# A change to a kernel

A Trainium2 kernel in Tile. Each change is traced through the code before it is run; then its result is given, and at the end why.

## The inputs

From the reference program:

~~~python
D_MODEL = 1024
BATCH = 1
SEQ = 256
DEPTH = 2
HEAD_DIM = 64
BLOCK = 128
A_HEADS = 8
A_KV = 2
WINDOW = 128
B_HEADS = 8
B_KV = 2
GRID_W = 64
C_WIDTH = 512
C_GROUPS = 4
C_GROUP_DIM = C_WIDTH // C_GROUPS
CHUNK = 128
N_BRANCH = 3
BRANCH_WIDTH = 512
ROPE_THETA = 10000.0
MEM_LEN = 256
X_HEADS = 4
X_HEAD_DIM = 128
X_WIDTH = X_HEADS * X_HEAD_DIM
D_FF = 2816
CONV_W = 3
ALPHA = (2 * DEPTH) ** 0.25
BETA = (8 * DEPTH) ** -0.25
LN_EPS = 1e-5
RMS_EPS = 1e-6
A_Q_W = A_HEADS * HEAD_DIM
A_KV_W = A_KV * HEAD_DIM
B_Q_W = B_HEADS * HEAD_DIM
B_KV_W = B_KV * HEAD_DIM
IN_SIZES = (A_Q_W, A_KV_W, A_KV_W, B_Q_W, B_KV_W, B_KV_W, 2 * C_WIDTH, N_BRANCH * D_MODEL)
D_IN = sum(IN_SIZES)
DEPTH_2 = 1
D_RNN = 1344
LRU_BLOCKS = 4
LRU_BLOCK_W = D_RNN // LRU_BLOCKS
CONV_W_2 = 4
LRU_C = 8.0
N_HEADS = 16
N_KV_GROUPS = 4
HEADS_PER_GROUP = N_HEADS // N_KV_GROUPS
CMP_BLOCK = 32
CMP_STRIDE = 16
SEL_BLOCK = 64
N_SELECT = 16
WINDOW_2 = 512
PHI_HIDDEN = 256
Q_BLOCK = 32
NEG_INF = -1e30
def setup_inputs(seed=0):
    out = dict(first_inputs(seed))
    for name, value in second_inputs(seed + 1).items():
        if name != "x":
            out[name + "_2"] = value
    return out
def setup_inputs(seed=0):
    import zlib
    import numpy as np
    out = dict(_drawn_inputs(seed))
    spreads = {}
    factors = {'b_gate': 4.512,
     'a_sink': 8.0,
     'b_q_gain': 8.0,
     'b_k_gain': 8.0,
     'c_ln_g': 8.0,
     'c_ln_b': 8.0,
     'c_bs': 8.0,
     'f_conv_b': 4.917,
     'gate_a_b_2': 8.0,
     'gate_x_b_2': 4.832,
     'phi_k_pe_2': 8.0,
     'phi_v_pe_2': 3.718,
     'q_norm_2': 8.0,
     'kc_norm_2': 8.0,
     'ks_norm_2': 8.0,
     'kw_norm_2': 8.0,
     'rel_bias_2': 2.701}
    for name, (base, spread) in spreads.items():
        noise = np.random.default_rng([zlib.crc32(name.encode()), seed]).standard_normal(out[name].shape)
        drawn = base * np.exp(spread * noise) if base else spread * noise
        out[name] = __import__('jax').numpy.asarray(drawn.astype(out[name].dtype))
    for name, factor in factors.items():
        out[name] = (out[name] * factor).astype(out[name].dtype)
    return out
~~~

## The kernel

This version passes the check below. Parts that the changes do not touch are left out, as marked.

~~~python
import math
from contextlib import ExitStack
from functools import partial
from itertools import chain
import numpy as np
import concourse.bass as bass
import concourse.tile as tile
from concourse import mybir
from concourse.masks import make_identity
F32 = mybir.dt.float32
F32R = mybir.dt.float32r
I32 = mybir.dt.int32
# ... lines 13 to 18 left out
DFF = 2816
NFF = DFF // 128
DRNN = 1344
RT = 12
RW = 112
ALPHA = (2 * L1) ** 0.25
LN_EPS = 1e-5
RMS_EPS = 1e-6
NEG = -1e30
MAGIC = 0x5F3759DF
LRU_ORDER = [("u", 0), ("g", 0), ("b", 0), ("u", 1), ("g", 1), ("b", 1), ("u", 2), ("g", 2), ("b", 2), ("u", 3),
             ("g", 3), ("b", 3)]
NSA = (6,) * 4 + (2, 3) * 6, 4, 2
ATT = (2,) * 8 + (1, 2) * 4, 4, 2
CROSS = (1,) * 4, 2, 1
# ... lines 34 to 39 stand in the diff
    t = w.reshape(k // kw, kw, n // nw, nw).transpose(2, 0, 1, 3).reshape(-1, kw, nw)
    c = t.shape[0] // per
    return np.ascontiguousarray(t.reshape(c, per, kw, nw).transpose(0, 2, 1, 3).reshape(c, kw, per * nw))
def pack_b(w):
    k, n = w.shape
    t = w.reshape(k // 128, 128, n // 512, 512).transpose(2, 0, 1, 3).reshape(-1, 2, 128, 512)
    return np.ascontiguousarray(t.transpose(0, 2, 1, 3).reshape(-1, 128, 1024))
def feat(v, w=128):
    v = np.asarray(v)
    return np.moveaxis(v.reshape(v.shape[:-1] + (v.shape[-1] // w, w)), -1, 0)
def _bucket(d):
    d = np.maximum(d, 0)
    df = np.maximum(d.astype(np.float32), np.float32(1.0))
    large = 16 + (np.log(df / np.float32(16)) / np.float32(math.log(8.0)) * np.float32(16)).astype(np.int32)
    return np.where(d < 16, d, np.minimum(large, 31))
def layout(x):
# ... lines 56 to 61 left out
    o["memT"] = np.ascontiguousarray(f["mem"][0].T.reshape(8, 128, S).transpose(1, 0, 2))
    half = 32
    inv = 10000.0 ** (-np.arange(half, dtype=np.float32) * (2.0 / 64))
# ... lines 65 to 78 left out
    for l in range(L1):
        w = f["w_in"][l]
        o[f"qa{l}"] = pack_b(w[:, :512])
        o[f"kv{l}"] = pack_b(np.concatenate([w[:, 512:768], w[:, 1280:1536]], 1))
# ... lines 83 to 88 left out
        o[f"mix{l}"] = pack_b(f["w_mix_out"][l])
        o[f"wq{l}"] = pack_b(f["x_wq"][l])
        o[f"wk{l}"] = pack_a(f["x_wkv"][l][:, :512])
        o[f"wv{l}"] = pack_b(f["x_wkv"][l][:, 512:])
        o[f"wo{l}"] = pack_b(f["x_wo"][l])
        up = f["f_w_up"][l].reshape(D, 2, NFF, 128).transpose(0, 2, 1, 3).reshape(D, 2 * DFF)
        o[f"upb{l}"], o[f"up{l}"] = pack_b(up[:, :512]), pack_a(up[:, 512:])
        o[f"down{l}"] = pack_b(f["f_w_down"][l])
# ... lines 97 to 102 left out
        for n in (1, 2, 3):
            o[f"ln{n}_{l}"] = np.stack([f[f"ln{n}_g"][l], f[f"ln{n}_b"][l]])
    layout2(f, o)
    return o
def layout2(f, o):
# ... lines 108 to 110 left out
    ur, ug, q, kc, vc, ks, vs, kw, vw, gn, ga, gb = (w[:, i:j] for i, j in zip(cut[:-1], cut[1:]))
    o["ur"], o["ug"] = pack_a(ur, RW), pack_a(ug, RW)
    o["q2"] = pack_b(q)
    o["k2"] = pack_b(np.concatenate([ks, kw], 1))
# ... lines 115 to 118 left out
    for key, name in (("lga", "gate_a_w"), ("lgx", "gate_x_w")):
        o[key] = np.concatenate([pack_a(g[name][b], RW, RW, 9) for b in range(4)])
    o["pa"] = pack_a(g["proj_a"], 128, RW, 6)
    o["pb"] = pack_a(g["proj_b"])
    o["wo2"] = pack_b(g["w_out"])
    o["minb"], o["min"] = pack_b(g["w_mlp_in"][:, :512]), pack_a(g["w_mlp_in"][:, 512:])
    o["mout"] = pack_b(g["w_mlp_out"])
    for key, name in (("pk", "phi_k_w1"), ("pv", "phi_v_w1")):
        o[key] = np.ascontiguousarray(g[name].reshape(4, 4, 128, 256).transpose(0, 2, 1, 3).reshape(4, 128, 1024))
# ... lines 128 to 135 left out
    o["nmix"], o["nmlp"] = g["norm_mix"], g["norm_mlp"]
# ... lines 137 to 144 left out
class Stream:
    def __init__(self, tc, pool, dram, order, tick, ahead=2, raw=4, parts=4):
        self.tc, self.nc, self.pool, self.dram, self.order = tc, tc.nc, pool, dram, order
        self.after, self.until, self.tick = (), 0, tick
        self.place = {}
# ... lines 150 to 152 left out
        self.raws, self.hl = {}, {}
    def load(self, i):
        key, c = self.order[i]
        a = self.dram[key][c]
# ... lines 157 to 160 left out
    def cut(self, i):
        r, p, w = self.raws.pop(i)
        if self.order[i][0] in self.whole:
            self.hl[i] = r
            return
        h, l = self.place.pop(i, None) or [self.pool.tile([128, 1024], F32R, name=f"w{c}", bufs=self.parts)
                                           for c in "hl"]
        with ExitStack() as st:
            for ins in self.after if self.split < self.until else ():
                st.enter_context(self.tc.issue_after(ins.ins))
            self.nc.scalar.copy(h[:p, :w], r[:p, :w])
            self.last = self.nc.vector.tensor_sub(l[:p, :w], r[:p, :w], h[:p, :w].bitcast(F32))
        self.hl[i] = (h, l)
    def take(self, key, upto=None):
        i = self.n
        assert self.order[i][0] == key, (self.order[i], key)
        while self.split < min(upto or i + 1 + self.ahead, len(self.order)):
            while self.loaded < min(self.split + 1, len(self.order)):
                self.load(self.loaded)
                self.loaded += 1
            self.cut(self.split)
            self.split += 1
        while self.loaded < min(self.split + self.raw - 1, len(self.order)):
            self.load(self.loaded)
            self.loaded += 1
# ... lines 186 to 197 stand in the diff
    def __init__(self, ctx, tc, a, out, dbg=None):
        self.ctx, self.tc, self.nc, self.a, self.out, self.dbg = ctx, tc, tc.nc, a, out, dbg or {}
        nc = self.nc
        self.base = ctx.enter_context(tc.tile_pool(name="base", bufs=1))
        self.ps = ctx.enter_context(tc.tile_pool(name="ps", bufs=1, space=bass.MemoryType.PSUM))
        wpool = ctx.enter_context(tc.tile_pool(name="w", bufs=1))
        order = []
        def add(key, lo=0, hi=None):
            n = a[key].shape[0]
            order.extend((key, c) for c in range(lo, n if hi is None else hi))
        for l in range(L1):
            for key in ("kv", "qa", "v", "u", "qb"):
                add(f"{key}{l}")
            for b in (2, 0, 1):
                for n in range(4 * b, 4 * b + 4):
# ... lines 213 to 221 stand in the diff
                add("wk1", 0, 1)
            add(f"upb{l}")
            add(f"up{l}")
            add(f"down{l}")
            if l == 0:
                add("wk1", 1, 2)
        self.order2(add)
        self.now, self.due, self.back, self.prev = 0, [], [], None
        self.w = Stream(tc, wpool, a, order, self.tick)
        self.ident = self.base.tile([128, 128], F32, name="ident")
        make_identity(nc, self.ident)
        self.eps = self.base.tile([128, 2], F32, name="eps")
        nc.vector.memset(self.eps[:, 0:1], LN_EPS)
        nc.vector.memset(self.eps[:, 1:2], RMS_EPS)
    def order2(self, add):
        for key in ("q2", "k2", "v2", "cc", "gn"):
            add(key)
# ... lines 239 to 249 left out
        for key in ("ga", "pa", "gb", "pb", "wo2", "minb", "min", "mout"):
            add(key)
# ... lines 252 to 254 left out
    def k4(self, shape=(128, 1024)):
        return self.base.tile(list(shape), F32, name="k4", bufs=4)
    def k2(self, shape=(128, 512)):
        return self.base.tile(list(shape), F32, name="k2", bufs=5)
    def mm(self, shape=(128, 512)):
        return self.ps.tile(list(shape), F32, name="mm", bufs=4)
# ... lines 261 to 263 left out
        return self.ps.tile(list(shape), F32, name="sc", bufs=2)
    def tp(self, shape=(128, 4, 128)):
        return self.ps.tile(list(shape), F32, name="tp", bufs=2)
    def tick(self):
# ... lines 268 to 270 left out
        for _, fn in due:
            fn()
        for g in list(self.back):
            if next(g, self) is self:
                self.back.remove(g)
    def later(self, n, fn):
        self.due.append((self.now + n, fn))
    def spawn(self, g):
        if next(g, self) is not self:
            self.back.append(g)
    def wait(self):
        return self.tc.issue_after(self.w.last.ins)
    def settle(self):
        while self.due or self.back:
            self.tick()
    def rstd(self, pool, var, eps, n, scale=1.0):
# ... lines 287 to 292 left out
        for _ in range(3):
# ... lines 294 to 298 left out
    def split(self, h, l, src):
        self.nc.scalar.copy(h, src)
        self.nc.vector.tensor_sub(l, src, h.bitcast(F32))
    def fm(self):
        return (self.fmp.tile([128, 8, S], F32R, name="fmh", bufs=2),
                self.fmp.tile([128, 8, S], F32R, name="fml", bufs=2))
    def mm_a(self, ps, w, xs, nw=128, kw=128, t0=0, start=True, stop=True):
# ... lines 306 to 308 left out
        for k in range(n):
            c = slice((t0 + k) * nw, (t0 + k + 1) * nw)
            self.nc.tensor.matmul(ps, wh[:kw, c], xh[k], start=start and k == 0, stop=False)
            self.nc.tensor.matmul(ps, wh[:kw, c], xl[k], start=False, stop=False)
            self.nc.tensor.matmul(ps, wl[:kw, c], xh[k], start=False, stop=stop and k == n - 1)
    def mm_b(self, outs, ws, xs, kt, ts=(0, 1)):
        xh, xl = xs
        k0, k_all = kt
        for t in ts:
            r = slice(t * 128, t * 128 + 128)
            for i, (wh, wl) in enumerate(ws):
                for j in range(2):
                    k = k0 + 2 * i + j
                    c = slice(j * 512, j * 512 + 512)
                    self.nc.tensor.matmul(outs[t], xh[:, k, r], wh[:, c], start=k == 0, stop=False)
                    self.nc.tensor.matmul(outs[t], xh[:, k, r], wl[:, c], start=False, stop=False)
                    self.nc.tensor.matmul(outs[t], xl[:, k, r], wh[:, c], start=False, stop=k == k_all - 1)
    def proj_b(self, key, xs, kn=8):
        outs = [self.mm() for _ in range(2)]
        for i in range(kn // 2):
            self.mm_b(outs, [self.w.take(key)], xs, (2 * i, kn))
        return outs
    def proj_first(self, key, xs):
        xh, xl = xs
        outs = [self.mm() for _ in range(2)]
        ws = [self.w.take(key) for _ in range(4)]
        for t in range(2):
            r = slice(t * 128, t * 128 + 128)
            for low in range(2):
                for k in range(8):
                    wh, wl = (w[:, k % 2 * 512:k % 2 * 512 + 512] for w in ws[k // 2])
# ... lines 340 to 342 left out
                        self.nc.tensor.matmul(outs[t], xh[:, k, r], wh, start=k == 0, stop=False)
                        self.nc.tensor.matmul(outs[t], xh[:, k, r], wl, start=False, stop=False)
            yield outs
    def turn(self, outs, n, done):
        src = [self.k2() for _ in range(2)]
        for t in range(2):
            self.nc.scalar.copy(src[t], outs[t])
        def go():
            for i in range(2):
                ps = self.mm((128, 2, S))
                for j in range(2):
                    c = slice((2 * i + j) * 128, (2 * i + j) * 128 + 128)
                    for t in range(2):
# ... lines 356 to 381 stand in the diff
            self.prev = op(*args, **kw)
    def norm_fm(self, t, sq, scale, eps, first, second):
        nc = self.nc
        sd, v, w, y = (self.sm.tile([128, 1], F32, name=n, bufs=2) for n in ("n_sd", "n_v", "n_w", "n_y"))
        halves = [slice(half * 512, half * 512 + 512) for half in range(2)]
        v_, q = nc.vector, self.q
        first(halves[0])
        q(v_.tensor_scalar, v, sq[:, :1], sq[:, 1:], scale, op0=OP.add, op1=OP.mult)
        q(v_.tensor_scalar, w, v, *eps, op0=OP.add, **({} if eps[1] is None else {"op1": OP.add}))
        nc.scalar.activation(sd, w, AF.Sqrt)
        first(halves[1])
        q(v_.reciprocal, y, sd)
        q(v_.scalar_tensor_tensor, w, y, w, y, op0=OP.mult, op1=OP.mult)
        q(v_.tensor_scalar, w, w, -0.5, 1.5, op0=OP.mult, op1=OP.add)
        q(v_.tensor_mul, y, y, w)
        return [second(y, c) for c in halves]
    def to_fm(self, t, halves, dst):
        nc = self.nc
        ts = slice(t * 128, t * 128 + 128)
        tps = []
        for src in halves:
            tp = self.tp()
            for k in range(4):
                nc.tensor.transpose(tp[:, k], src[:, k * 128:k * 128 + 128], self.ident)
            tps.append(tp)
        for half in range(2):
            ks = slice(half * 4, half * 4 + 4)
            a = nc.scalar.copy(dst[0][:, ks, ts], tps[half])
        for half in range(2):
# ... lines 411 to 420 stand in the diff
            if lead:
                lead()
            first = self.proj_first(key, dst)
            for t in range(2):
                with self.tc.high_priority():
# ... lines 426 to 432 stand in the diff
            nc.sync.dma_start(lnp[i], self.a[key][i][None].to_broadcast([128, D]))
        ss, sq = (self.sm.tile([128, 2, 2], F32, name=f"ln_{n}", bufs=2) for n in ("s", "q"))
        m0, mu, d = (self.sm.tile([128, 2, 1], F32, name=f"ln_{n}", bufs=2) for n in ("m0", "mu", "d"))
        def add(t, half, out):
            c = slice(half * 512, half * 512 + 512)
            nc.vector.scalar_tensor_tensor(x[:, t, c], x[:, t, c], ALPHA, out, op0=OP.mult, op1=OP.add,
                                           accum_out=ss[:, t, half:half + 1])
            if not half:
                nc.vector.tensor_scalar(m0[:, t], ss[:, t, :1], -1.0 / 512, None, op0=OP.mult)
            nc.scalar.activation(self.k2(), x[:, t, c], AF.Square, bias=m0[:, t], accum_out=sq[:, t, half:half + 1])
        def norm(t):
            def first(c):
                self.q(nc.vector.scalar_tensor_tensor, x[:, t, c], x[:, t, c], mu[:, t], lnp[0][:, c], op0=OP.subtract,
                       op1=OP.mult)
            def second(r, c):
                self.q(nc.vector.scalar_tensor_tensor, x[:, t, c], x[:, t, c], r, lnp[1][:, c], op0=OP.mult,
                       op1=OP.add)
                return x[:, t, c]
            self.q(nc.vector.tensor_scalar, mu[:, t], ss[:, t, :1], ss[:, t, 1:], 1.0 / D, op0=OP.add, op1=OP.mult)
            self.q(nc.vector.tensor_scalar, d[:, t], mu[:, t], m0[:, t], None, op0=OP.add)
# ... lines 453 to 459 stand in the diff
        for i in range(4):
            nc.tensor.transpose(tp[:, i], src[:, i * 128:i * 128 + 128], self.ident)
        c = slice(lo, lo + 4), slice(t * 128, t * 128 + 128)
        parts = []
        for j in range(2):
            r, o = slice(j * 64, j * 64 + 64), slice(64 - j * 64, 128 - j * 64)
            h, l = q[j][r, c[0], c[1]], q[j][o, c[0], c[1]]
            if gain is None:
                nc.scalar.copy(h, tp[r])
            else:
                nc.scalar.mul(h, tp[r], gain[r])
            parts.append((r, h.bitcast(F32), l))
        for r, h, l in parts:
# ... lines 473 to 510 left out
    def probs_t(self, pr, pt, t):
# ... lines 512 to 515 left out
        self.nc.scalar.copy(pt[:, :, :, t * 128:t * 128 + 128].rearrange("p j k q -> p (j k) q"), tp)
    def attend(self, units, ticks, lag, lag2):
        ticks = iter(ticks)
        for unit in units:
            if unit:
                unit[0]()
                self.later(lag, unit[1])
                if unit[2]:
                    self.later(lag + lag2, unit[2])
            for _ in range(next(ticks) if unit else 1):
                yield
    def gqa(self, qt, kz, v, sink, mask, o, ready, whole):
# ... lines 528 to 530 left out
        for p in range(4):
            g = p // 2
            at = {}
            def scores(p, g, t, at):
                if t == 0:
                    at["pt"] = self.k4((128, 2, 2, S))
                s = self.sc()
                for j in range(2):
                    self.scores(s[:, j], qt[j][:, p, t * 128:t * 128 + 128], (kz[0][:, g], kz[1][:, g]))
                at[t] = self.softmax(s, 0.125, None if sink is None else sink[:, 2 * p:2 * p + 2],
                                     None if mask is None else mask[:, t], ACT_A and mask is not None)
            def sums(p, g, at):
# ... lines 543 to 548 left out
                whole.append(p)
# ... lines 550 to 570 left out
    def head_norm(self, ps, nh, pool, put, dup=False):
# ... lines 572 to 580 left out
        for _ in range(RSTD_LAG):
            yield
        for t in range(2):
            rb = r[:, t, :, None].to_broadcast([128, nh, 64])
            with self.wait():
                if dup:
                    xn = self.k4((128, 8, 2, 64))
# ... lines 588 to 594 left out
    def mixer(self, l, x, xs, outs):
        nc, tc, w, a = self.nc, self.tc, self.w, self.a
        with ExitStack() as st:
            pool = st.enter_context(tc.tile_pool(name=f"mix{l}", bufs=1))
            row = a[f"row{l}"]
            rowp = pool.tile([128, 264], F32, name="rowp")
            nc.sync.dma_start(rowp, row[None, :264].to_broadcast([128, 264]))
            hb = pool.tile([128, 24], F32, name="hb")
            macc = pool.tile([128, 8, S], F32, name="macc")
            o = {i: (pool.tile([128, 4, S], F32R, name="oh", bufs=2), pool.tile([128, 4, S], F32R, name="ol", bufs=2))
                 for i in (2, 0, 1)}
            with tc.tile_pool(name=f"att{l}", bufs=1) as att:
                self.att = att
                room = [self.fmp.tile([128, 2048], F32, name=f"room{c}", tag=f"fm{c}", bufs=2) for c in "hl"]
                self.mixer_parts(l, x, xs, outs, att, rowp, hb, macc, o, room)
                self.branch(l, 2, xs, pool, hb, macc, o)
                if l == 0:
                    self.spawn(self.load_mem())
# ... lines 613 to 619 stand in the diff
        kz = [[att.tile([128, 2, S], F32R, name=f"k{j}", bufs=2) for j in range(2)] for _ in range(2)]
        va, vb = (att.tile([128, 2, 128], F32, name="v", bufs=2) for _ in range(2))
        tabs = att.tile([128, 4, 2, 64], F32, name="btab")
        def put_k(kd, kz, t):
            tp = self.tp()
            for g in range(2):
                nc.tensor.transpose(tp[:, g], kd[:, g].rearrange("p a d -> p (a d)"), self.ident)
            ts = slice(t * 128, t * 128 + 128)
            self.split(kz[0][:, :, ts], kz[1][:, :, ts], tp[:, :2])
        ready, self.whole = ([], []), ([], [], [])
        def rope_q(outs):
            for t in range(2):
                qr = room[0][:, 512 * t:512 * t + 512].rearrange("p (h d) -> p h d", d=64)
                self.rope_mul(qr, outs[t].rearrange("p (h d) -> p h d", d=64),
                              (self.rope[:, 0, t], self.rope[:, 1, t]), 8, 32, att)
                self.later(Q_LAG, partial(self.heads_t, qr.rearrange("p h d -> p (h d)"), t, q[0]))
                if t:
                    self.later(Q_LAG + 1, lambda: ready[0].append(1))
                yield
        def rope_k(t, k, tabs, w, kz, n):
            c = 1024 + 512 * t + (256 if w == 16 else 0)
            kd = room[0][:, c:c + 256].rearrange("p (g a d) -> p g a d", a=2, d=64)
            self.rope_mul(kd, k, tabs, 2, w, att, dup=True)
            self.later(n, partial(put_k, kd, kz, t))
        def rope_qb(t, qn):
            qr = self.k2((128, 8, 64))
            self.rope_mul(qr, qn, (tabs[:, 0, t], tabs[:, 1, t]), 8, 16, att)
            self.later(QB_LAG, partial(self.heads_t, qr.rearrange("p h d -> p (h d)"), t, q[1]))
            if t:
                self.later(QB_LAG + 1, lambda: ready[1].append(1))
# ... lines 650 to 653 left out
        outs = outs or self.proj_b(f"kv{l}", xs)
# ... lines 655 to 658 left out
        for t in range(2):
            rope_k(t, pv[t][:, 0], (self.rope[:, 0, t], self.rope[:, 1, t]), 32, kz[0], KV_LAG)
            nc.scalar.copy(va[:, t], outs[t][:, 128:256])
            nc.scalar.copy(vb[:, t], outs[t][:, 384:512])
        self.spawn(self.head_norm([p[:, 2] for p in pv], 2, att, lambda t, kn: rope_k(
            t, kn, (tabs[:, 2, t], tabs[:, 3, t]), 16, kz[1], KB_LAG)))
        self.spawn(rope_q(self.proj_b(f"qa{l}", xs)))
        self.back.append(self.attend(chain(self.gqa(q[0], kz[0], va, rowp[:, :8], self.wmask, o[0], ready[0], self.whole[0]),
                                           self.gqa(q[1], kz[1], vb, None, None, o[1], ready[1], self.whole[1])), *ATT))
        cln, cbs, wst = room[1][:, :1024], room[1][:, 1024:1536], room[1][:, 1536:].rearrange("p (g s) -> p g s", g=4)
# ... lines 669 to 673 left out
        def norm_v(outs):
# ... lines 675 to 691 left out
            for _ in range(GV_LAG):
                yield
            for g in range(4):
                mx = self.mm((128, 2, 128))
# ... lines 696 to 702 left out
                self.whole[2].append(g)
# ... lines 704 to 706 left out
        for n in range(4):
            ps = self.mm((128, S))
            self.mm_a(ps, w.take(f"u{l}"), self.fmk(xs))
            nc.scalar.activation(ut[:, n], ps, AF.Gelu)
        outs = self.proj_b(f"qb{l}", xs)
        self.spawn(self.head_norm([out.rearrange("p (h d) -> p h d", d=64) for out in outs], 8, att, rope_qb))
    def branch(self, l, b, xs, pool, hb, macc, o, merged=None):
        nc, w = self.nc, self.w
        ob = ([o[b][0][:, k] for k in range(4)], [o[b][1][:, k] for k in range(4)])
        for np_ in range(4):
            g = pool.tile([128, 2, S], F32, name="gates", bufs=2)
            for i in range(2):
                n = b * 8 + 2 * np_ + i
                ps = self.mm((128, S))
                self.mm_a(ps, w.take(f"gate{l}"), self.fmk(xs))
                nc.scalar.activation(g[:, i], ps, AF.Tanh, bias=hb[:, n:n + 1], scale=0.5)
            wt = w.take(f"br{l}")
            while len(self.whole[b]) < 4:
                self.tick()
            ps = self.mm((128, 2, S))
            for n in range(2):
                self.mm_a(ps[:, n], wt, ob, t0=4 * n)
# ... lines 729 to 735 left out
            if merged is not None:
                nc.scalar.mul(merged[0][:, ns], m, 0.5)
                nc.vector.scalar_tensor_tensor(merged[1][:, ns], m, 0.5, merged[0][:, ns].bitcast(F32),
# ... lines 739 to 741 left out
    def mem_keys(self, l, h):
        ps = self.mm((128, S))
        self.mm_a(ps, self.w.take(f"wk{l}"), self.fmk(self.mem))
        self.nc.scalar.copy(self.kt[:, h], ps)
    def cross(self, l, x, outs):
        nc, tc, w = self.nc, self.tc, self.w
        with ExitStack() as st:
# ... lines 749 to 751 left out
            qt = pool.tile([128, 4, S], F32, name="qt")
            v = pool.tile([128, 2, 512], F32, name="v")
            o = (pool.tile([128, 4, S], F32R, name="oh"), pool.tile([128, 4, S], F32R, name="ol"))
            pts = [self.k4((128, 2, 2, S)) for _ in range(2)]
            at = {}
            def scores(p, t):
                s = self.sc()
                for j in range(2):
                    nc.tensor.matmul(s[:, j], qt[:, 2 * p + j, t * 128:t * 128 + 128], kt[:, 2 * p + j],
                                     start=True, stop=True)
                at[p, t] = self.softmax(s, 128 ** -0.5)
            def sums(p, t):
                ts = slice(t * 128, t * 128 + 128)
                op = self.mm((128, 2, 128))
                for j in range(2):
                    h = 2 * p + j
                    for k in range(2):
                        nc.tensor.matmul(op[:, j], v[:, k, h * 128:h * 128 + 128], pts[p][:, j, k, ts],
                                         start=k == 0, stop=k == 1)
# ... lines 771 to 781 stand in the diff
            self.settle()
# ... lines 783 to 789 stand in the diff
        cb, ck = fp[:, 24:68], fp[:, 68:200]
        with ExitStack() as st:
            pool = st.enter_context(tc.tile_pool(name=f"ff{l}", bufs=1))
            ah = pool.tile([128, NFF, S], F32R, name="ah")
            al = pool.tile([128, NFF, S], F32R, name="al")
            def conv(y, j, i, ps):
                c = i * NFF + j
                k = [ck[:, q * 44 + c:q * 44 + c + 1] for q in range(3)]
                nc.scalar.activation(y[:, i], ps, AF.Identity, bias=cb[:, c:c + 1], scale=k[1])
                nc.vector.scalar_tensor_tensor(y[:, i, 1:], ps[:, :S - 1], k[0], y[:, i, 1:],
                                               op0=OP.mult, op1=OP.add)
                nc.vector.scalar_tensor_tensor(y[:, i, :S - 1], ps[:, 1:], k[2], y[:, i, :S - 1],
                                               op0=OP.mult, op1=OP.add)
            def gate(y, j):
                nc.scalar.activation(y[:, 0], y[:, 0], AF.Gelu)
                nc.vector.tensor_mul(y[:, 0], y[:, 0], y[:, 1])
                self.split(ah[:, j], al[:, j], y[:, 0])
            def both(j, ps):
                y = self.k2((128, 2, S))
                for i in range(2):
                    conv(y, j, i, ps[:, i])
                gate(y, j)
            self.turn(outs, TURN, both)
            for j in range(2, NFF):
                y = self.k2((128, 2, S))
                for i in range(2):
                    ps = self.mm((128, S))
                    self.mm_a(ps, w.take(f"up{l}"), self.fmk(xs))
# ... lines 818 to 825 stand in the diff
        self.fmp = ctx.enter_context(tc.tile_pool(name="fm", bufs=1))
        self.sm = ctx.enter_context(tc.tile_pool(name="sm", bufs=1))
        x = base.tile([128, 2, D], F32, name="x")
        xs = self.fm()
        self.fb = ExitStack()
        fb = self.fb.enter_context(tc.tile_pool(name="fb", bufs=1))
        for i in range(4):
            self.load_fm(a["xT"], xs, 2 * i)
            if i < 2:
                self.w.load(i)
                self.w.loaded += 1
        self.rope = fb.tile([128, 4, 2, 64], F32, name="rope")
        nc.sync.dma_start(self.rope, a["rope"])
        self.wmask = fb.tile([128, 2, S], F32, name="wmask")
        self.featp = []
        for l in range(L1):
            t = fb.tile([128, 200], F32, name=f"featp{l}")
            nc.sync.dma_start(t, a[f"feat{l}"])
            self.featp.append(t)
        self.kt = fb.tile([128, 4, S], F32, name="kt")
        self.mem = (fb.tile([128, 8, S], F32R, name="memh"), fb.tile([128, 8, S], F32R, name="meml"))
        outs = None
# ... lines 848 to 853 left out
    def rms(self, x, key):
        nc = self.nc
        g = self.k4()
        nc.sync.dma_start(g, self.a[key][None].to_broadcast([128, D]))
        ss = self.sm.tile([128, 2, 2], F32, name="rn_ss", bufs=2)
        def add(t, half, out=None):
            c = slice(half * 512, half * 512 + 512)
            if out is not None:
                nc.vector.tensor_add(x[:, t, c], x[:, t, c], out)
            nc.scalar.activation(self.k2(), x[:, t, c], AF.Square, accum_out=ss[:, t, half:half + 1])
        def norm(t):
            xn = self.k4()
            def first(c):
                self.q(nc.vector.tensor_mul, xn[:, c], x[:, t, c], g[:, c])
            def second(r, c):
                self.q(nc.vector.tensor_scalar, xn[:, c], xn[:, c], r, None, op0=OP.mult)
                return xn[:, c]
            return self.norm_fm(t, ss[:, t], 1.0 / D, (RMS_EPS, None), first, second)
        def alone(t):
            for half in range(2):
                add(t, half)
            return norm(t)
        return add, alone if key == "nmix" else norm
    def load_mem(self):
        for k in range(0, 8, 2):
            self.load_fm(self.a["memT"], self.mem, k)
# ... lines 880 to 885 left out
    def phi_steps(self, zts, w2, kc, vcz, kcg):
        nc = self.nc
        hp = self.sc((128, 256))
        for c in range(4):
            raws = [self.w.take("pk"), self.w.take("pv")]
# ... lines 891 to 907 left out
        hv = self.k4((128, 2, 4, 2, 64))
# ... lines 909 to 930 left out
        for _ in range(3):
# ... lines 932 to 954 left out
    def lru_steps(self, xs, ya, pool, prm):
# ... lines 956 to 958 left out
        for kind, b in LRU_ORDER:
            if kind == "u":
                xc = xcs[b] = pool.tile([RW, 3, S], F32, name="xc", bufs=2)
                for i in range(3):
                    n = 3 * b + i
                    ps = self.mm((128, S))
                    self.mm_a(ps[:RW], w.take("ur"), self.fmk(xs), nw=RW)
# ... lines 966 to 976 left out
            if kind == "g":
                ug = self.yp.tile([RW, 3, S], F32, name="ug", tag=f"yah{b}", bufs=1)
                for i in range(3):
                    ps = self.mm((128, S))
                    self.mm_a(ps[:RW], w.take("ug"), self.fmk(xs), nw=RW)
# ... lines 982 to 990 left out
            for key, bias in (("lga", ba), ("lgx", bx)):
                wt = w.take(key)
                r = pool.tile([RW, 3, S], F32, name=key, bufs=1)
                for n in range(3):
                    ps = self.mm((128, S))
                    self.mm_a(ps[:RW], wt, ([xh[:, k] for k in range(3)], [xl[:, k] for k in range(3)]),
                              nw=RW, kw=RW, t0=3 * n)
                    nc.scalar.activation(r[:, n], ps[:RW], AF.Tanh, bias=bias[:, 3 * b + n:3 * b + n + 1], scale=0.5)
                ri.append(r)
                yield
            self.back.append(self.lru_tail(pool, b, *ri, xc, ug, cl, ya))
    def lru_tail(self, pool, b, tr, ti, xc, ug, cl, ya):
        nc = self.nc
        al = self.yp.tile([RW, 3, S], F32, name="al", tag=f"yal{b}", bufs=1)
        for n in range(3):
            c = cl[:, 3 * b + n:3 * b + n + 1]
            nc.scalar.activation(al[:, n], tr[:, n], AF.Exp, bias=c, scale=c)
# ... lines 1008 to 1012 left out
        for n in range(3):
            a2 = self.k2((RW, S))
            nc.scalar.activation(a2, al[:, n], AF.Square)
# ... lines 1016 to 1021 left out
        for n in range(3):
            nc.vector.tensor_tensor_scan(tr[:, n], al[:, n], ti[:, n], 0.0, op0=OP.mult, op1=OP.add)
        yield
        nc.vector.scalar_tensor_tensor(tr, tr, 0.5, ug, op0=OP.mult, op1=OP.mult)
        h, l = (self.yp.tile([RW, 3, S], F32R, name=f"ya{c}", tag=f"ya{c}{b}", bufs=1) for c in "hl")
        self.split(h, l, tr)
        ya.append((h, l))
    def nsa_units(self, qt, ks, v, vcz, gt, pcs, yb):
# ... lines 1030 to 1032 left out
        def scores(i, t, at):
            h, pr = 2 * i, i % 2
            tb, tcb = at["tb"], at["tcb"]
            if t == 0:
                at["pts"] = [self.k4((128, 2, 2, S)) for _ in range(2)]
                at["pct"] = self.sm.tile([128, S], F32, name="pct", bufs=2)
            ts = slice(t * 128, t * 128 + 128)
# ... lines 1040 to 1042 left out
            p = [self.pr(t) for _ in range(2)] if t else [self.pr(t)]
# ... lines 1044 to 1046 left out
            if t:
                sw = self.mm((128, 2, S))
            ss = [self.sc((128, 272)) for _ in range(2)]
            for j in range(2):
                q, lo = qt[j][:, i, ts], 0 if t else 128
                self.scores(ss[j], q, [k[:, g, lo:lo + 272] for k in ks])
                if t:
                    self.scores(sw[:, j], q, [k[:, g, 272:] for k in ks])
# ... lines 1055 to 1088 left out
        def probs_t(t, at):
            p, pc = at[t]
            pts = at["pts"]
            ts = slice(t * 128, t * 128 + 128)
            if t:
                for b in range(2):
# ... lines 1095 to 1098 left out
                    nc.scalar.copy(pts[b][:, :, :, ts], tp)
            else:
# ... lines 1101 to 1104 left out
                for b in range(2):
                    nc.scalar.copy(pts[b][:, :, 0, ts], tp[:, b])
            tp = self.mm((128, 128))
            nc.tensor.transpose(tp, pc.rearrange("p a b -> p (a b)"), self.ident)
            nc.scalar.copy(at["pct"][:, ts], tp)
# ... lines 1110 to 1130 left out
    def block2(self, x, xs, outs):
        nc, tc, w, a = self.nc, self.tc, self.w, self.a
        with ExitStack() as st:
# ... lines 1134 to 1144 left out
            qt = [pool.tile([128, 8, S], F32R, name=f"qt{j}") for j in range(2)]
            ks = [pool.tile([128, 4, 528], F32R, name=f"ks{j}") for j in range(2)]
            vcz = pool.tile([128, 4, 128], F32, name="vcz")
            nc.gpsimd.memset(vcz, 0.0)
            for k in ks:
# ... lines 1150 to 1159 left out
            self.later(5, rate)
# ... lines 1161 to 1163 left out
            def put_q(half, t, qn):
                self.later(2, partial(self.heads_t, qn.rearrange("p h d -> p (h d)"), t, qt, 4 * half, gq))
            for half in range(2):
                outs = self.proj_b("q2", xs) if half else outs
                self.spawn(self.head_norm([out.rearrange("p (h d) -> p h d", d=64) for out in outs], 8, self.sm,
                                          partial(put_q, half)))
            outs = self.proj_b("k2", xs)
            def put_k(kn, t, i):
                tp = self.tp()
                for g in range(4):
                    nc.tensor.transpose(tp[:, g], kn[:, 4 * i + g].rearrange("p a d -> p (a d)"), self.ident)
                c = 272 + 128 * t if i else 128 - 128 * t
                kh, kl = (k[:, :, c:c + 128] for k in ks)
# ... lines 1177 to 1179 left out
            def put_ks(t, kn):
                for i in range(2):
                    self.later(2 + i, partial(put_k, kn, t, i))
# ... lines 1183 to 1185 left out
            for t in range(2):
                nc.scalar.copy(v[:, t], outs[t])
            zts = []
            for kind in range(2):
                zt = self.k4((128, 16, 60))
                for gp in range(2):
                    ps = self.mm((128, S))
                    self.mm_a(ps, w.take("cc"), self.fmk(xs))
                    for gl in range(2):
                        for par in range(2):
# ... lines 1196 to 1199 left out
                            eng = nc.vector.tensor_copy if par else nc.scalar.copy
# ... lines 1201 to 1203 left out
                zts.append(zt)
            ps = self.mm((128, S))
            self.mm_a(ps, w.take("gn"), self.fmk(xs))
            gs = self.k2((48, S))
            nc.scalar.copy(gs, ps[:48])
# ... lines 1209 to 1216 left out
            self.later(2, gates)
# ... lines 1218 to 1220 left out
            yb = self.fm()
            phi = self.phi_steps(zts, w2, [k[:, :, 256:271] for k in ks], vcz, kcg)
            self.phi_done = False
            self.tbp = st.enter_context(tc.tile_pool(name="tbp", bufs=1))
            self.back.append(self.attend(self.nsa_units(qt, ks, v, vcz, gt, pcs, yb), *NSA))
            with tc.tile_pool(name="lru", bufs=1) as lp:
                prm = rp[:, :4 * RT], rp[:, 4 * RT:5 * RT], rp[:, 5 * RT:6 * RT], rp[:, 6 * RT:7 * RT], cl
                for i, _ in enumerate(self.lru_steps(xs, ya, lp, prm)):
                    if i < 4:
                        next(phi)
                    elif i == 4:
                        self.back.append(phi)
                for g in self.back:
                    if g.gi_code.co_name == "lru_tail":
                        for _ in g:
# ... lines 1236 to 1240 left out
            for n in range(8):
                ps = self.mm((128, S))
                self.mm_a(ps, w.take("ga"), self.fmk(xs))
                nc.scalar.activation(macc[:, n], ps, AF.Tanh, scale=0.5)
            for n in range(8):
                ps = self.mm((128, S))
                for c in range(2):
                    self.mm_a(ps, w.take("pa"), [[ya[k // 3][i][:, k % 3] for k in range(6 * c, 6 * c + 6)] for i in range(2)], kw=RW,
                              start=c == 0, stop=c == 1)
                nc.vector.scalar_tensor_tensor(macc[:, n], macc[:, n], 1.0, ps, op0=OP.add, op1=OP.mult)
            for n in range(8):
                ps = self.mm((128, S))
                self.mm_a(ps, w.take("gb"), self.fmk(xs))
                nc.scalar.activation(gb[:, n], ps, AF.Tanh, scale=0.5)
            self.settle()
            for n in range(8):
                m, gn = macc[:, n], gb[:, n]
                ps = self.mm((128, S))
                self.mm_a(ps, w.take("pb"), self.fmk(yb))
                nc.vector.scalar_tensor_tensor(gn, gn, 1.0, ps, op0=OP.add, op1=OP.mult)
                nc.vector.tensor_add(m, m, gn)
                if n == 0:
                    merged = (pool.tile([128, 8, S], F32R, name="mgh", tag="qt0"),
                              pool.tile([128, 8, S], F32R, name="mgl", tag="qt1"))
                nc.scalar.mul(merged[0][:, n], m, 0.5)
# ... lines 1266 to 1272 stand in the diff
            def square(j, ps):
                y = self.k2((128, 2, S))
                nc.scalar.activation(y, ps, AF.Relu)
                nc.vector.tensor_mul(y, y, y)
                self.split(zh[:, 2 * j:2 * j + 2], zl[:, 2 * j:2 * j + 2], y)
            self.turn(outs, TURN, square)
            for j in range(2, 16):
                ps = self.mm((128, 2, S))
                for i in range(2):
                    self.mm_a(ps[:, i], w.take("min"), self.fmk(xs))
                square(j, ps)
            for half in range(2):
                c = slice(half * 512, half * 512 + 512)
# ... lines 1286 to 1308 left out
~~~

## The check

Each version is built for the chip and then run in the instruction-level simulator with its race detector on. The run must end, and the outputs must be finite and agree with the reference within bounds. A version can fail by a data race, a semaphore race, a deadlock, NaN or inf, wrong values, a read of memory that it has not written, or a refusal by the build. The simulator fills memory that was never written with NaN and refuses most reads of bytes that still belong to an earlier tile. Tile gives a tile its slot at its first write; tiles of one tag take their slots in the order in which the code first writes them, while other ready work may be reordered; a deadlock over slots is found when the kernel is built.

## Change 1, to the kernel above

~~~diff
--- before.py
+++ after.py
@@ -34,6 +34,7 @@
 KV_LAG, KB_LAG, Q_LAG, QB_LAG, GV_LAG = 4, 7, 4, 5, 2
 RSTD_LAG = 2
 TURN = 2
+CROSS_LAG = 2
 ACT_A, ACT_N = False, False
 def pack_a(w, nw=128, kw=128, per=8):
     k, n = w.shape
@@ -186,12 +187,11 @@
         self.n += 1
         self.tick()
         return self.hl.pop(i)
-    def take_last(self, key, pool, more):
-        n = self.n
-        for i in range(2):
-            self.place[n + 2 + i] = [pool.tile([128, 1024], F32R, name=f"w{c}", bufs=2) for c in "hl"]
-            self.place[n + 6 + i] = [m.rearrange("p k t -> p (k t)")[:, i * 1024:i * 1024 + 1024] for m in more]
-        return [self.take(key, n + 8) for _ in range(4)]
+    def take_last(self, key, places, more):
+        n, m = self.n, len(places) + 2
+        self.place.update((n + 2 + i, t) for i, t in enumerate(places))
+        self.place.update((n + m + 2 + i, t) for i, t in enumerate(more))
+        return [self.take(key, n + m + 2 + len(more)) for _ in range(m)]
     def hold(self, after):
         self.after, self.until = after, self.split + 2
 class Program:
@@ -213,9 +213,8 @@
                     add(f"gate{l}", 2 * n, 2 * n + 2)
                     add(f"br{l}", n, n + 1)
             add(f"mix{l}")
-            add(f"wk{l}", 2 * l, 2 * l + 1)
             add(f"wq{l}")
-            add(f"wk{l}", 2 * l + 1, 4)
+            add(f"wk{l}", 2 * l, 4)
             add(f"wv{l}")
             add(f"wo{l}")
             if l == 0:
@@ -356,26 +355,24 @@
                         self.nc.tensor.transpose(ps[:, j, t * 128:t * 128 + 128], src[t][:, c], self.ident)
                 done(i, ps)
         self.later(n, go)
-    def proj_last(self, key, xs, kn, pool, more, done):
+    def proj_last(self, key, xs, kn, places, more, done):
         w, n = self.w, kn // 2
-        halves = [[self.mm() for _ in range(2)] for _ in range(2)] if n == 2 else [[self.mm() for _ in range(2)]]
-        if n > 2:
-            for half in range(2):
-                for i in range(n - 4 * half):
-                    self.mm_b(halves[half], [w.take(key)], xs, (2 * i, kn))
-                if not half:
-                    for t in range(2):
-                        done(t, 0, halves[0][t])
-                    halves.append([self.mm() for _ in range(2)])
-        ws = w.take_last(key, pool, more)
+        m = len(places) + 2
+        halves = {}
+        def step(c, wt, ts):
+            half, i = divmod(c, n)
+            if half not in halves:
+                halves[half] = [self.mm() for _ in range(2)]
+            self.mm_b(halves[half], [wt], xs, (2 * i, kn), ts)
+            if i == n - 1:
+                for t in ts:
+                    done(t, half, halves[half][t])
+        for c in range(2 * n - m):
+            step(c, w.take(key), (0, 1))
+        ws = w.take_last(key, places, more)
         for t in range(2):
-            if n == 2:
-                for half in range(2):
-                    self.mm_b(halves[half], ws[2 * half:2 * half + 2], xs, (0, kn), (t,))
-                    done(t, half, halves[half][t])
-            else:
-                self.mm_b(halves[1], ws, xs, (kn - 8, kn), (t,))
-                done(t, 1, halves[1][t])
+            for i in range(m):
+                step(2 * n - m + i, ws[i], (t,))
             yield
     def q(self, op, *args, **kw):
         with self.tc.issue_after(self.prev.ins) if self.prev else ExitStack():
@@ -411,10 +408,18 @@
             ks = slice(half * 4, half * 4 + 4)
             v = nc.vector.tensor_sub(dst[1][:, ks, ts], tps[half], dst[0][:, ks, ts].bitcast(F32))
         self.w.hold((a, v))
-    def finish(self, wkey, xs, kn, add, norm, key, lead=None):
+    def rooms(self, tiles):
+        return [[t.rearrange("p k t -> p (k t)")[:, i * 1024:i * 1024 + 1024] for t in tiles] for i in range(2)]
+    def finish(self, wkey, xs, kn, add, norm, key, lead=None, more=0, room=None):
         with self.tc.tile_pool(name="last", bufs=1) as pool:
+            places = [[pool.tile([128, 1024], F32R, name=f"w{c}{i}") for c in "hl"] for i in range(2 + more)]
+            behind = self.rooms(self.fm())
+            if room:
+                places += self.rooms(room)
+            if lead:
+                behind.append([self.base.tile([128, 1024], F32R, name="k4", bufs=4) for _ in range(2)])
             halves = []
-            for t, _ in enumerate(self.proj_last(wkey, xs, kn, pool, self.fm(), add)):
+            for t, _ in enumerate(self.proj_last(wkey, xs, kn, places, behind, add)):
                 with self.tc.high_priority():
                     halves.append(norm(t))
             dst = self.fm()
@@ -426,7 +431,7 @@
                     self.to_fm(t, halves[t], dst)
                 outs = next(first)
         return dst, outs
-    def add_ln(self, x, key, xs, wkey, kn, nkey, lead=None, then=None):
+    def add_ln(self, x, key, xs, wkey, kn, nkey, then=None, **kw):
         nc = self.nc
         lnp = [self.k4(), self.k4()]
         for i in range(2):
@@ -453,7 +458,7 @@
             self.q(nc.vector.scalar_tensor_tensor, d[:, t], d[:, t], -1.0, d[:, t], op0=OP.mult, op1=OP.mult)
             halves = self.norm_fm(t, sq[:, t], 1.0 / D, (d[:, t], LN_EPS), first, second)
             return then(t) if then else halves
-        return self.finish(wkey, xs, kn, add, norm, nkey, lead)
+        return self.finish(wkey, xs, kn, add, norm, nkey, **kw)
     def heads_t(self, src, t, q, lo=0, gain=None):
         nc = self.nc
         tp = self.mm((128, 4, 128)) if gain is None else self.tp()
@@ -613,7 +618,7 @@
                 self.branch(l, 0, xs, pool, hb, macc, o)
                 merged = self.fm()
                 self.branch(l, 1, xs, pool, hb, macc, o, merged)
-            return self.add_ln(x, f"ln1_{l}", merged, f"mix{l}", 8, f"wq{l}", lambda: self.mem_keys(l, 2 * l))
+            return self.add_ln(x, f"ln1_{l}", merged, f"mix{l}", 8, f"wq{l}", more=2)
     def mixer_parts(self, l, x, xs, outs, att, rowp, hb, macc, o, room):
         nc, w, a = self.nc, self.w, self.a
         q = [[att.tile([128, 4, S], F32R, name=f"q{j}", bufs=2) for j in range(2)] for _ in range(2)]
@@ -771,11 +776,11 @@
                 self.split(o[0][:, 2 * p:2 * p + 2, ts], o[1][:, 2 * p:2 * p + 2, ts], op)
             def unit(p, t):
                 return (partial(scores, p, t), lambda: self.probs_t(at[p, t], pts[p], t), None)
-            self.turn(outs, 1, lambda i, ps: nc.scalar.copy(qt[:, 2 * i:2 * i + 2], ps))
+            self.turn(outs, TURN, lambda i, ps: nc.scalar.copy(qt[:, 2 * i:2 * i + 2], ps))
             units = [unit(p, t) for p in range(2) for t in range(2)]
-            for h in range(2 * l + 1, 4):
+            self.later(CROSS_LAG, lambda: self.back.append(self.attend(units, *CROSS)))
+            for h in range(2 * l, 4):
                 self.mem_keys(l, h)
-            self.back.append(self.attend(units, *CROSS))
             outs = self.proj_b(f"wv{l}", self.mem)
             for t in range(2):
                 nc.scalar.copy(v[:, t], outs[t])
@@ -783,7 +788,8 @@
             for t in range(2):
                 for p in range(2):
                     sums(p, t)
-            return self.add_ln(x, f"ln2_{l}", o, f"wo{l}", 4, f"upb{l}", None if l else lambda: self.mem_keys(1, 0))
+            return self.add_ln(x, f"ln2_{l}", o, f"wo{l}", 4, f"upb{l}",
+                               lead=None if l else lambda: self.mem_keys(1, 0))
     def ffn(self, l, x, xs, outs):
         nc, tc, w = self.nc, self.tc, self.w
         fp = self.featp[l]
@@ -818,8 +824,9 @@
                     conv(y, j, i, ps)
                 gate(y, j)
             if l + 1 < L1:
-                return self.add_ln(x, f"ln3_{l}", (ah, al), f"down{l}", NFF, f"kv{l + 1}", lambda: self.mem_keys(1, 1))
-            return self.add_ln(x, f"ln3_{l}", (ah, al), f"down{l}", NFF, "q2", None, self.rms(x, "nmix")[1])
+                return self.add_ln(x, f"ln3_{l}", (ah, al), f"down{l}", NFF, f"kv{l + 1}",
+                                   lead=lambda: self.mem_keys(1, 1))
+            return self.add_ln(x, f"ln3_{l}", (ah, al), f"down{l}", NFF, "q2", self.rms(x, "nmix")[1], room=self.mem)
     def run(self):
         nc, tc, a, ctx = self.nc, self.tc, self.a, self.ctx
         base = self.base
@@ -1266,7 +1273,7 @@
                 nc.vector.scalar_tensor_tensor(merged[1][:, n], m, 0.5, merged[0][:, n].bitcast(F32),
                                                op0=OP.mult, op1=OP.subtract)
             gst.close()
-            xs, outs = self.finish("wo2", merged, 8, *self.rms(x, "nmlp"), "minb")
+            xs, outs = self.finish("wo2", merged, 8, *self.rms(x, "nmlp"), "minb", room=ks)
         with tc.tile_pool(name="mlp", bufs=1) as pool:
             zh = pool.tile([128, 32, S], F32R, name="zh")
             zl = pool.tile([128, 32, S], F32R, name="zl")
~~~

### Trace

1. Hunks in order.
   - `CROSS_LAG = 2` is a new constant.
   - `take_last` now takes a list of `places` and a list `more`. It works on `place`, `hl` and the ring tags `wh`, `wl` (4 buffers each).
   - The order list moves chunk `2l` of `wk{l}` from before `wq{l}` to after it.
   - `proj_last` is rewritten around `step(c, wt, ts)` and touches the four `mm` banks.
   - `finish` gets `rooms`, `more`, `room`, tags `wh0`.. in pool `last`, the `fm` tiles, and two `k4` tiles when `lead` is given.
   - `add_ln` moves `then` and passes `**kw`.
   - `mixer` drops its lead and passes `more=2`.
   - `cross` uses `TURN` for `qt`, starts `attend` through `later(CROSS_LAG, ...)`, and runs `mem_keys` for `range(2 * l, 4)` on `kt`.
   - `cross` and `ffn` pass `lead` by name; `ffn` for l=1 passes `room=self.mem`; block 2 passes `room=ks`.

2. Does `take_last` index the right chunks? Take mix0: kn=8, n=4, 8 chunks, 4 places, m=6. Two ordinary steps run (c=0,1), and the last `take` has split up to `i + 1 + ahead`, so chunks n and n+1 are already in the ring. Places cover n+2..n+5, that is mix chunks 4..7. Chunks n+6 and n+7 (wq 0,1) use the ring, and n+8, n+9 (wq 2,3) use the two `behind` pairs. The bound n+6+2+2 = n+10 fits. The ring holds n, n+1, n+6, n+7, four pairs. This closes.

3. With a lead, wo0: kn=4, 4 chunks, 2 places, m=4. Chunk n+4 is wk1[0], n+5 is upb 0, and n+6..n+8 are upb 1..3, matching three `behind` pairs. For down0, 22 chunks: 18 ordinary, 4 last, then wk1[1] and kv1 0..3. For down1 with `room`, 16 ordinary and 6 last (c=16..21), then q2. All counts agree.

4. Does `step` accumulate correctly? For down1, c=10 gives half 0, i=10, and `done` for both t. c=11 opens half 1 at i=0, `start=k == 0`. c=21 is i=10, k=20,21, `stop` at 21. For mix0, t=0 runs c=2..7, closing half 0 at c=3 and half 1 at c=7, then t=1 repeats. Each of the four outputs is its own `mm` tile with 4 buffers, so no two open groups share a bank. The Trainium skill's PSUM page says a second `first_mm` in the same bank × quadrant would clear the first group's bits; separate banks avoid that. Closed.

5. Are the borrowed rooms legal? `self.mem` is 8×256 = 2048 columns, two slices of 1024. `ks` is 4×528 = 2112 columns, and the slices end at 2048. Both are F32R in SBUF. `mem` is last read by l=1's `mem_keys` and `wv`, earlier in code. `fb` is likely still open, since `ck` of `featp` is read by the last `conv`. `ks` was last read by the NSA scores before `self.settle()`. Whether another tile takes a `ks` tag lies in lines left out.

6. The `k4` borrowing: in ln2_0 the two `lnp` tiles plus two `behind` tiles make 4 of 4 buffers. The preceding `pts` are read by `sums`, written before `add_ln`, so their slots come free. Nothing in `finish` asks for a further `k4`. No cycle appears. The growth of `last` to 32 KiB comes after `att` has closed; its total cannot be formed here.

7. Argument passing: `add_ln(..., "q2", self.rms(x, "nmix")[1], room=...)` binds the function to `then`, as intended, and `lead`, `more` and `room` reach `finish`. Closed.

8. Now `cross` for l=0. Who writes `kt[:, 0]` and `kt[:, 1]` before the first scores? Before the change, `mem_keys(0, 0)` ran as the lead, `mem_keys(0, 1..3)` ran in the loop, and only then did `self.back.append(self.attend(...))` follow. Now the append is queued first, by `self.later(CROSS_LAG, ...)`, and all four `mem_keys` follow.

9. Run the ticks by hand with now = N. `turn(outs, TURN, ...)` queues `go` at N+2, and the lambda is queued at N+2 behind it. `mem_keys(0, 0)` evaluates `self.w.take(...)` as an argument, and `take` ends in `self.tick()`: tick 1, now N+1, nothing due. Its matmuls and `copy(self.kt[:, h], ps)` then write `kt[:, 0]`.

10. `mem_keys(0, 1)` also calls `take` before `mm_a`: tick 2, now N+2. `go` writes `qt`, then the lambda appends `attend`. The same `tick` goes on to `for g in list(self.back)`, a list taken after the due functions, and `next(g, self)` enters `attend`, whose first act is `unit[0]()`, i.e. `scores(0, 0)`. It reads `kt[:, 2 * p + j]` for j=0,1, so `kt[:, 0]` and `kt[:, 1]`. The copy into `kt[:, 1]` is issued only after this `take` returns.

11. Could an earlier write fill `kt[:, 1]`? `self.kt` is allocated once in `run`, and the only printed writer is `mem_keys`. For l=0 the slice has no earlier write: `mem_keys(1, 0)` and `mem_keys(1, 1)` run as leads after this point. Tile derives dependencies from code order, so the later copy becomes a write after the read, not its source.

12. A second instance: `CROSS` has one tick per unit. Tick 3 (`mem_keys(0, 2)`) runs `scores(0, 1)`. Tick 4, inside the `take` of `mem_keys(0, 3)`, runs `scores(1, 0)`, which reads `kt[:, 3]` before its copy. For l=1 both are safe: `kt` 0 and 1 come from leads, tick 2 falls in `mem_keys(1, 3)`, and `scores(1, 0)` comes at tick 4 inside the `wv` takes.

13. The first lines of `tick` are left out. The reading used is that `later(n)` means the n-th following tick, as `self.now + n` suggests. If the due list were taken before the counter advances, everything would fall one tick later, `scores(0, 0)` would land in `mem_keys(0, 2)` and `scores(1, 0)` in the first `wv` take, and both reads would be covered. That is the one way out.

14. Weighing: indexing, banks, rooms and `k4` close. The read of `kt[:, 1]` in layer 0 before any write holds on every schedule under the ordinary tick count, and `kt[:, 3]` repeats it. The bytes are unwritten, so the simulator sees its NaN fill there; the cause is a read of never-written memory, ranked above a report of the resulting NaN. The forecast is a failure by that read.

Verdict before the run: it reads memory that it has not written, or goes out of bounds (chance of passing: 14 in 100).

### Result

The version read memory that it had not written, or went out of bounds.

~~~text
RuntimeError: Attempt to read data for sbuf tensor kt_113 (id: 21) accessed memory that's uninitialized
~~~

## Trying a fix

Step 10 found it: the read of `kt_113` is `scores(0, 0)` on `kt[:, 1]`, run inside tick 2 before `mem_keys(0, 1)` copies. Step 12's `kt[:, 3]` is the same slip. `CROSS_LAG` sets both, so one later start must cover them.

~~~diff
--- before.py
+++ after.py
@@ -35,5 +35,5 @@
 RSTD_LAG = 2
 TURN = 2
-CROSS_LAG = 2
+CROSS_LAG = 3
 ACT_A, ACT_N = False, False
 def pack_a(w, nw=128, kw=128, per=8):
~~~

In layer 0, `scores(0, 0)` now runs in the `take` of `mem_keys(0, 2)`, after `kt[:, 1]` is written; `scores(1, 0)` falls in the first `wv` take, after `kt[:, 3]`. Layer 1 has all keys by tick 2. `settle` still runs the last `probs_t`. The one added tick changes no tile count. The main risk is a fault hidden behind this one, in the borrowed rooms, so a pass is likely but not certain. Chance of passing: 82 in 100.

The patched version passed the check.

The run confirms that the start at tick 3 clears the fault; the patched version was not run on a chip. It cures the order. Layer 1, already safe, also starts `attend` one tick later. "Layer 1 has all keys by tick 2" is early: `kt[:, 3]` is copied after that tick, before tick 3. "`settle` still runs the last `probs_t`" fails for layer 0, where the fourth `wv` take runs it.

## Why change 1 failed

A dependency in Tile follows code order, so a copy traced after a read is ordered behind it and cannot supply it. Before the change, `self.back.append(self.attend(units, *CROSS))` stood after the whole `mem_keys` loop, and head 0 came from a lead, so each head was written before any scores. A chip would read whatever the bytes held and compute wrong scores.

The trace in hindsight. Steps 9 and 10 decided it, with step 11 on the sole printed writer. Step 6's "Nothing in `finish` asks for a further `k4`" is true for ln2_0, of which it speaks: the lead makes `finish` itself allocate the two `k4` tiles already counted, and that `norm` takes no other. It must not be carried over to `down1`, which has no lead and so borrows no `k4`, but passes `self.rms(x, "nmix")[1]`, whose `norm` calls `self.k4()` for `xn` inside `finish`; the trace did not count that case. Step 13 rested on left-out lines of `tick`; the result settles that doubt, since the one-tick-later reading would cover both reads. Steps 5 and 6 left open who else uses the `ks` tags and the space sum; the patched version keeps both borrowings and passed. The second instance in step 12 is gone there as well.

To carry over. When a producer loop is moved behind a consumer started by a tick count, list for each tick which slice the consumer reads and whether the producer's write, which follows its own tick, has already been issued, for every layer separately.
